# Encoder layer: bidirectional HGRN and gated delta mixers, then squared-ReLU MLP

A Trainium2 kernel in Tile, and a series of changes to it. Each change is traced through the code, then its result is given.

The kernel normalises 512 rows of `x`, transposes them into `hh` and `hl`, and projects them in column tiles; the projection matmuls are done as three products of split high and low parts. Generators such as `decays`, `delta_first`, `hgrn_head` and `delta_second` are run as jobs: `column_tile` takes four steps (`i` = 0 to 3), and each step calls `steps_after()` if it is set and then `advance()`, which calls `step()` on every running job. `delta_first` sends triangular blocks to the DRAM tile `m_sp`, `substitution` loads them into `Y`, inverts them on the Vector engine and writes `x_sp` and `xt_sp` for `delta_second`. Working tiles come from 20 slots of tag "w" and six PSUM banks of tag "mx"; PE instructions keep their written order, and dependencies between tiles are tracked in the order in which the code emits them. The mixed heads then go through `w_out`, a second norm, a squared-ReLU MLP and a final norm.

## The inputs

The reference program's inputs, by name, type and shape:

~~~text
x: float32 [1, 512, 2048]
norm1_w: float32 [1, 2048]
w_in: float32 [1, 2048, 9248]
hg_lb_logits_fwd: float32 [2, 1024]
hg_lb_logits_bwd: float32 [2, 1024]
hg_norm_w: float32 [1, 128]
gdn_conv_w: float32 [1, 4, 3072]
gdn_a_log: float32 [1, 2, 8]
gdn_dt_bias: float32 [1, 2, 8]
gdn_norm_w: float32 [1, 128]
w_out: float32 [1, 2048, 2048]
norm2_w: float32 [1, 2048]
w_mlp_in: float32 [1, 2048, 8192]
w_mlp_out: float32 [1, 8192, 2048]
final_norm_w: float32 [2048]
~~~

## The kernel

This version passes the check below. Parts that the changes do not touch are left out, as marked.

~~~python
from contextlib import ExitStack
import concourse.bass as bass
from concourse import mybir
from concourse._compat import with_exitstack
from concourse.masks import make_identity
F32 = mybir.dt.float32
F32R = mybir.dt.float32r
I32 = mybir.dt.int32
AF = mybir.ActivationFunctionType
ALU = mybir.AluOpType
AX = mybir.AxisListType
PSUM = bass.MemoryType.PSUM
DRAM = bass.MemoryType.DRAM
P = 128
T = 512
NT = T // P
D = 2048
KT = D // P
FF = 4 * D
HD = 128
NH = 8
EPS = 1e-6
BIG = 1e30
DK_SCALE = HD ** -0.5
HQ, HFF, HFB, HI, HG, GQ, GK, GV, GZ, GB = (i * 1024 for i in range(10))
@with_exitstack
def encoder_layer_kernel(ctx, tc, x, norm1_w, w_in, lb_fwd, lb_bwd, hg_norm_w, conv_w,
                         a_log, dt_bias, gdn_norm_w, w_out, norm2_w, w_mlp_in, w_mlp_out,
                         final_norm_w, out, dbg=None):
    nc = tc.nc
    act, dve, pool, pe, sp = nc.scalar, nc.vector, nc.gpsimd, nc.tensor, nc.sync
    x = x[0]
    w_in, w_out, w_mlp_in, w_mlp_out = w_in[0], w_out[0], w_mlp_in[0], w_mlp_out[0]
    out = out[0]
    def show(name, ap):
        if dbg and name in dbg:
            sp.dma_start(dbg[name], ap)
    def after(later, first):
        tc.add_manual_dep(getattr(later, "ins", later), getattr(first, "ins", first).name,
                          mybir.DependencyInfo(mybir.DependencyClass.NoSync, mybir.DependencyReason.DATA),
                          reason="issue order")
    const = ctx.enter_context(tc.tile_pool(name="const", bufs=1))
    big = ctx.enter_context(tc.tile_pool(name="big", bufs=1))
    wp = ctx.enter_context(tc.tile_pool(name="wp", bufs=1))
    small = ctx.enter_context(tc.tile_pool(name="small", bufs=2))
    psp = ctx.enter_context(tc.tile_pool(name="psp", bufs=2, space=PSUM))
    psm = ctx.enter_context(tc.tile_pool(name="psm", bufs=6, space=PSUM))
    dram = ctx.enter_context(tc.tile_pool(name="dram", bufs=1, space=DRAM))
    RAW_BUFS, HL_BUFS = 3, 3
    SUB_RATE = 800.0
    def bank(name):
        return psm.tile([P, 512], F32, tag="mx", name=name)
    def pbank(name):
        return psp.tile([P, 512], F32, tag="pj", name=name)
    def split(raw, name):
        wh = wp.tile([P, 1024], F32R, tag="wh", name="wh_" + name, bufs=HL_BUFS)
        wl = wp.tile([P, 1024], F32R, tag="wl", name="wl_" + name, bufs=HL_BUFS)
        act.activation(wh, raw, AF.Copy)
        dve.tensor_tensor(wl, raw, wh.bitcast(F32), ALU.subtract)
        return wh, wl
    def load_cols(w, k0, c0, name):
        with tc.high_priority():
            raw = wp.tile([P, 1024], F32, tag="raw", name="raw_" + name, bufs=RAW_BUFS)
            ld = sp.dma_start(raw.rearrange("p (k c) -> p k c", c=P),
                              w[k0 * P:(k0 + 8) * P, c0:c0 + P].rearrange("(k p) c -> p k c", p=P))
            if name.startswith("gk0"):
                after(ld, x_last)
            wh, wl = split(raw, name)
        return wh.rearrange("p (k c) -> p k c", c=P), wl.rearrange("p (k c) -> p k c", c=P)
    def load_rows(w, k0, c0, name):
        with tc.high_priority():
            raw = wp.tile([P, 1024], F32, tag="raw", name="raw_" + name, bufs=RAW_BUFS)
            sp.dma_start(raw.rearrange("p (k c) -> p k c", c=512),
                         w[k0 * P:(k0 + 2) * P, c0:c0 + 512].rearrange("(k p) c -> p k c", p=P))
            wh, wl = split(raw, name)
        return wh.rearrange("p (k c) -> p k c", c=512), wl.rearrange("p (k c) -> p k c", c=512)
    def mm3(ps, ah, al, bh, bl, start, stop):
        pe.matmul(ps, ah, bh, start=start, stop=False)
        pe.matmul(ps, ah, bl, start=False, stop=False)
        return pe.matmul(ps, al, bh, start=False, stop=stop)
    def project(w, c0, rh, rl, name, width=P, between=None):
        ps = pbank("pj_" + name)
        for half in range(2):
            if width == P:
                wh, wl = load_cols(w, half * 8, c0, f"{name}_{half}")
            else:
                with tc.high_priority():
                    raw = wp.tile([P, 1024], F32, tag="raw", name=f"raw_{name}_{half}", bufs=RAW_BUFS)
                    rv = raw.rearrange("p (k c) -> p k c", c=P)
                    pool.memset(rv, 0.0)
                    ld = sp.dma_start(rv[:, :, 0:width], w[half * 1024:(half + 1) * 1024,
                                                           c0:c0 + width].rearrange("(k p) c -> p k c", p=P))
                    after(ld, x_last)
                    wh, wl = split(raw, f"{name}_{half}")
                wh = wh.rearrange("p (k c) -> p k c", c=P)
                wl = wl.rearrange("p (k c) -> p k c", c=P)
            for quarter in range(2):
                for j in range(quarter * 4, quarter * 4 + 4):
                    k = half * 8 + j
                    if between is not None:
                        between(k)
                    mm3(ps, wh[:, j], wl[:, j], rh[:, k], rl[:, k], k == 0, k == KT - 1)
                yield ps
    x_in = [big.tile([P, 2, D], F32, tag=tg, name="x_" + tg) for tg in ("B00", "B10")]
# ... lines 105 to 110 left out
    ident = const.tile([P, P], F32, name="ident")
    make_identity(nc, ident)
    eps_c = const.tile([P, 1], F32, name="eps_c")
    dve.memset(eps_c, EPS)
    mhalf = const.tile([P, 1], F32, name="mhalf")
    dve.memset(mhalf, -0.5)
    phalf = const.tile([P, 1], F32, name="phalf")
    dve.memset(phalf, 0.5)
    vec = const.tile([P, 66], F32, name="vec")
    N1, N2, LBF, LBB, HGN, GDN = 0, 16, 32, 48, 64, 65
    ph1 = ExitStack()
    c1 = ph1.enter_context(tc.tile_pool(name="c1", bufs=1))
    wk = ph1.enter_context(tc.tile_pool(name="wk", bufs=1))
    WK_BUFS = 20
    def work(name):
        return wk.tile([P, 512], F32, tag="w", name=name, bufs=WK_BUFS)
    def v4(ap):
        return ap.rearrange("p (n t) -> p n t", t=P)
    convc = c1.tile([P, 96], F32, name="convc")
    lbc = c1.tile([P, 4, 8], F32, name="lbc")
# ... lines 131 to 144 left out
    def lower_bounds():
        mx = small.tile([P, 8], F32, name="lbmx")
        e0 = small.tile([P, 8], F32, name="lbe0")
        e1 = small.tile([P, 8], F32, name="lbe1")
# ... lines 149 to 159 left out
    hh = big.tile([P, KT, T], F32R, tag="A0", name="hh")
    hl = big.tile([P, KT, T], F32R, tag="A1", name="hl")
    def rms_scale(ss, n, width, name, post=None):
        r = small.tile([P, n], F32, name="rs_" + name, tag=f"rs{n}", bufs=4)
        dve.tensor_scalar(r, ss, 1.0 / width, EPS, ALU.mult, ALU.add)
        return r, pool.tensor_tensor(r, r, mhalf.to_broadcast([P, n]), ALU.pow)
    def row_norms():
        for t in range(NT):
            ss = small.tile([P, 4], F32, name=f"ss1_{t}", tag="ss1")
# ... lines 169 to 175 left out
            s1 = small.tile([P, 1], F32, name=f"s1_{t}", tag="s1")
            dve.tensor_reduce(s1, ss, AX.X, ALU.add)
            r, last_pow = rms_scale(s1, 1, D, f"n1_{t}")
            dve.tensor_scalar(xs[t], xs[t], r, None, ALU.mult)
        return last_pow
    def h_transposes(ks):
        bs = [bank(f"tr1_{k}") for k in ks]
        for t in range(NT):
            for k, ps in zip(ks, bs):
                pe.transpose(out=ps[:, t * P:(t + 1) * P], in_=xs[t][:, k * P:(k + 1) * P], identity=ident)
        for k, ps in zip(ks, bs):
            act.activation(hh[:, k], ps, AF.Copy, scale=vec[:, N1 + k:N1 + k + 1])
            dve.scalar_tensor_tensor(hl[:, k], ps, vec[:, N1 + k:N1 + k + 1], hh[:, k].bitcast(F32),
                                     ALU.mult, ALU.subtract)
    ctx.enter_context(tc.manual_schedule(engines={mybir.EngineType.PE}))
    with tc.high_priority():
        small_vectors()
        x_pow = row_norms()
    tris = v4(work("tris"))
    up, lo, zero = tris[:, 0], tris[:, 1], tris[:, 2]
    upi = c1.tile([P, P], I32, name="upi")
    loi = c1.tile([P, P], I32, name="loi")
    neg_up = c1.tile([P, P], F32, name="neg_up")
    neg_lo = c1.tile([P, P], F32, name="neg_lo")
    pos_lo = c1.tile([P, P], F32, name="pos_lo")
    rst = c1.tile([P, T], F32, name="rst")
    def tri(dst, src, fill, lower, strict=False):
        s = -1 if lower else 1
        pool.affine_select(dst, src, pattern=[[s, P]], compare_op=ALU.is_gt if strict else ALU.is_ge,
                           fill=fill, base=0, channel_multiplier=-s)
    one = c1.tile([P, P], F32, name="one")
    def masks():
        pool.memset(one, 1.0)
        pool.memset(zero, 0.0)
        tri(up, one, 0.0, False)
        tri(lo, one, 0.0, True)
        dve.tensor_copy(upi, up)
        dve.tensor_copy(loi, lo)
        tri(neg_up, zero, -BIG, False)
        tri(neg_lo, zero, -BIG, True)
        tri(pos_lo, zero, BIG, True)
        pool.memset(rst, 1.0)
        pool.memset(rst[:, 0:T:32], 0.0)
    masks()
    CF64, CF128, WBF, SFX, CB64, CB128, WAB, PFX, TOTF, TOTB = range(10)
    beta = c1.tile([P, NT, 16], F32, name="beta")
    cum = c1.tile([P, 10, NT, 8], F32, name="cum")
    gdec = c1.tile([P, 6, NT, 8], F32, name="gdec")
    EGF, EGB, KSF, KSB, DLF, DLB = range(6)
    gc_rows = dram.tile([16, T], F32, name="gc_rows")
    def decays():
        yield "ba"
        pba = banks_of.pop("ba")
        ba = work("ba")
        act.activation(ba[0:32, :], pba[0:32, :], AF.Copy)
        yield 1
        pn = bank("pban")
        for n in range(NT):
            pe.transpose(out=pn[:, n * 32:(n + 1) * 32], in_=ba[0:32, n * P:(n + 1) * P],
                         identity=ident[0:32, 0:32])
        nat = pn[:, 0:128].rearrange("p (n c) -> p n c", c=32)
        act.activation(beta, nat[:, :, 0:16], AF.Sigmoid)
        dtb = small.tile([P, 16], F32, name="dtb")
        nal = small.tile([P, 16], F32, name="nal")
        sp.dma_start(dtb, dt_bias.rearrange("o d h -> o (d h)").to_broadcast([P, 16]))
        sp.dma_start(nal, a_log.rearrange("o d h -> o (d h)").to_broadcast([P, 16]))
        ebase = small.tile([P, 1], F32, name="ebase")
        dve.memset(ebase, 2.718281828459045)
        after(pool.tensor_tensor(nal, ebase.to_broadcast([P, 16]), nal, ALU.pow), x_pow)
        tw = work("sp")
        t5 = tw[:, 0:5 * 64].rearrange("p (i n c) -> p i n c", i=5, c=16)
        xa, e, s, s2, acc = (t5[:, i] for i in range(5))
        b16 = dtb.unsqueeze(1).to_broadcast([P, NT, 16])
        dve.tensor_tensor(xa, nat[:, :, 16:32], b16, ALU.add)
        dve.tensor_scalar(e, xa, -1.0, None, ALU.mult)
        dve.tensor_tensor(e, e, xa, ALU.min)
        act.activation(e, e, AF.Exp)
        dve.tensor_scalar(s, e, 2.0, None, ALU.add)
        dve.reciprocal(s, s)
        dve.tensor_tensor(s, e, s, ALU.mult)
        dve.tensor_tensor(s2, s, s, ALU.mult)
        dve.tensor_scalar(acc, s2, 1.0 / 17, None, ALU.mult)
        for c in (15, 13, 11, 9, 7, 5, 3):
            dve.scalar_tensor_tensor(acc, acc, 1.0 / c, s2, ALU.add, ALU.mult)
        dve.scalar_tensor_tensor(acc, acc, 1.0, s, ALU.add, ALU.mult)
        dve.tensor_scalar(xa, xa, 0.0, None, ALU.max)
        dve.scalar_tensor_tensor(acc, acc, 2.0, xa, ALU.mult, ALU.add)
        dve.tensor_scalar(nal, nal, -1.0, None, ALU.mult)
        g = c1.tile([P, NT, 16], F32, name="g")
        dve.tensor_tensor(g, acc, nal.unsqueeze(1).to_broadcast([P, NT, 16]), ALU.mult)
        show("beta", beta.rearrange("p n c -> p (n c)"))
        show("g", g.rearrange("p n c -> p (n c)"))
        yield 4
        cw = [work("cm0"), work("cm1")]
        cm = [v4(cw[0])[:, i] for i in range(4)] + [v4(cw[1])[:, i] for i in range(4)]
        upb, lob, wbf, wab, ups, los = cm[:6]
        pool.tensor_copy(upb, up)
        pool.memset(upb[0:64, 64:128], 0.0)
        pool.tensor_copy(lob, lo)
        pool.memset(lob[64:128, 0:64], 0.0)
        tri(los, one, 0.0, True, strict=True)
        tri(ups, one, 0.0, False, strict=True)
        pool.tensor_copy(wbf, upb)
        pool.tensor_scalar(wbf[0:64, 0:64], los[0:64, 0:64], -1.0, None, ALU.mult)
        pool.tensor_copy(wab, lob)
        pool.tensor_scalar(wab[64:128, 64:128], ups[64:128, 64:128], -1.0, None, ALU.mult)
        pc = bank("pcum")
        for i, (m, d) in enumerate(((upb, 0), (up, 0), (wbf, 0), (los, 0), (lob, 1), (lo, 1), (wab, 1),
                                    (ups, 1), (one, 0), (one, 1))):
            pe.matmul(pc[:, i * 32:(i + 1) * 32], m, g[:, :, d * 8:(d + 1) * 8], start=True, stop=True)
        dve.tensor_copy(cum, pc[:, 0:320].rearrange("p (i n h) -> p i n h", i=10, h=8))
        for i, j in ((EGF, CF128), (EGB, CB128), (KSF, SFX), (KSB, PFX), (DLF, TOTF), (DLB, TOTB)):
            act.activation(gdec[:, i], cum[:, j], AF.Exp)
# ... lines 289 to 297 left out
    def conv_silu(ps, ch, name):
        y = work("cv_" + name)
        w = [convc[:, 24 * j + ch:24 * j + ch + 1] for j in range(4)]
        act.activation(y, ps, AF.Copy, scale=w[2])
        dve.scalar_tensor_tensor(y[:, 2:T], ps[:, 0:T - 2], w[0], y[:, 2:T], ALU.mult, ALU.add)
        dve.scalar_tensor_tensor(y[:, 1:T], ps[:, 0:T - 1], w[1], y[:, 1:T], ALU.mult, ALU.add)
        dve.scalar_tensor_tensor(y[:, 0:T - 1], ps[:, 1:T], w[3], y[:, 0:T - 1], ALU.mult, ALU.add)
        act.activation(y, y, AF.Silu)
        return y
    k_sp = dram.tile([NH, P, T], F32, name="k_sp")
    m_sp = dram.tile([P, 64, 64], F32, name="m_sp")
    c_sp = dram.tile([2, NH, NT, 64, 64], F32, name="c_sp")
    x_sp = dram.tile([P, 64, 64], F32, name="x_sp")
    xt_sp = dram.tile([P, 64, 64], F32, name="xt_sp")
    ccol = c1.tile([P, 2, NT, 8], F32, name="ccol")
    ssk = c1.tile([P, NT, 8], F32, name="ssk")
    def bcast_rows(d, h, name):
        gb = work(name)
        sp.dma_start(gb, gc_rows[d * 8 + h:d * 8 + h + 1, :].to_broadcast([P, T]))
        return gb
    def decay_matrix(gb, wa, wb, mask, sign, h):
        for n in range(NT):
            for half, w in ((0, wa), (1, wb)):
                c = n * P + half * 64
                dve.scalar_tensor_tensor(gb[:, c:c + 64], gb[:, c:c + 64], cum[:, w, n, h:h + 1],
                                         mask[:, half * 64:half * 64 + 64], ALU.subtract, ALU.add)
        act.activation(gb, gb, AF.Exp, scale=sign)
    def delta_first(h):
        yield f"gk{h}"
        k = conv_silu(banks_of.pop(f"gk{h}"), NH + h, f"k{h}")
        sp.dma_start(k_sp[h], k)
        yield 2
        yield ("decays",)
        gbs = [bcast_rows(d, h, f"gb1_{d}_{h}") for d in range(2)]
        decay_matrix(gbs[0], CF128, CF64, pos_lo, -1.0, h)
        decay_matrix(gbs[1], WAB, CB64, neg_lo, 1.0, h)
        yield 2
        G = bank(f"G{h}")
        for n in range(NT):
            c = slice(n * P, (n + 1) * P)
            pe.matmul(G[:, c], k[:, c], k[:, c], start=True, stop=True)
        junk = work(f"junk{h}")
        for n in range(NT):
            c = slice(n * P, (n + 1) * P)
            dve.scalar_tensor_tensor(junk[:, c], G[:, c], 1.0, ident, ALU.mult, ALU.mult,
                                     accum_out=ssk[:, n, h:h + 1])
        rk2 = small.tile([P, NT], F32, name=f"rk2_{h}", tag="rk2")
        dve.tensor_scalar(rk2, ssk[:, :, h], EPS, None, ALU.add)
        dve.reciprocal(rk2, rk2)
        nck = small.tile([P, 2, NT], F32, name=f"nck_{h}", tag="nck")
        for d in range(2):
            dve.tensor_tensor(ccol[:, d, :, h], beta[:, :, d * 8 + h], rk2, ALU.mult)
            dve.tensor_scalar(nck[:, d], ccol[:, d, :, h], -1.0, None, ALU.mult)
        for d in range(2):
            gb = gbs[d]
            for n in range(NT):
                c = slice(n * P, (n + 1) * P)
# ... lines 355 to 362 left out
    def substitution():
        Y = big.tile([P, 64, 64], F32, tag="B10", name="Y")
        prod = wk.tile([P, 1024], F32, name="prod")
        with tc.high_priority():
            sp.dma_start(Y[0:64], m_sp[0:64])
            sp.dma_start(Y[64:128], m_sp[64:128])
        for j in range(1, 63):
            n = 63 - j
            pv = prod[:, 0:n * j].rearrange("p (i c) -> p i c", c=j)
            dve.tensor_tensor(pv, Y[:, j:j + 1, 0:j].to_broadcast([P, n, j]),
                              Y[:, j + 1:64, j:j + 1].to_broadcast([P, n, j]), ALU.mult)
            dve.tensor_tensor(Y[:, j + 1:64, 0:j], Y[:, j + 1:64, 0:j], pv, ALU.add)
            yield 2 * (n * j + 70)
        pool.memset(Y.rearrange("p r c -> p (r c)")[:, 0:4096:65], 1.0)
        sp.dma_start(x_sp, Y)
        for q in range(8):
            xt = work(f"xt{q}")
            xv = xt.rearrange("p (c r) -> p c r", r=64)
            act.activation(xv, Y[:, :, q * 8:(q + 1) * 8].rearrange("p r c -> p c r"), AF.Copy)
            sp.dma_start(xt_sp[:, q * 8:(q + 1) * 8, :], xv)
        yield 0
    mixh = big.tile([P, NH, T], F32, tag="B00", name="mixh")
    def head_norm(o, qcol, wcol, dst, name):
        o4 = v4(o)
        ss = small.tile([P, NT], F32, name="oss_" + name, tag="oss")
# ... lines 388 to 390 left out
        r = small.tile([P, NT], F32, name="orr_" + name, tag="orr")
        if qcol is None:
            dve.tensor_scalar(r, ss, DK_SCALE * DK_SCALE / HD, EPS, ALU.mult, ALU.add)
            pool.tensor_tensor(r, r, mhalf.to_broadcast([P, NT]), ALU.pow)
            dve.tensor_scalar(r, r, DK_SCALE, None, ALU.mult)
        else:
            dve.tensor_tensor(r, qcol, qcol, ALU.mult)
            dve.tensor_tensor(r, r, ss, ALU.mult)
            dve.tensor_scalar(r, r, 1.0 / HD, EPS, ALU.mult, ALU.add)
            pool.tensor_tensor(r, r, mhalf.to_broadcast([P, NT]), ALU.pow)
            dve.tensor_tensor(r, r, qcol, ALU.mult)
        dve.tensor_tensor(v4(on), o4, r.unsqueeze(2).to_broadcast([P, NT, P]), ALU.mult)
        yield 3
        act.activation(dst, transpose4(on, "on_" + name), AF.Copy, scale=wcol)
    def transpose4(src, name):
        pt = bank("tr_" + name)
        for n in range(NT):
            pe.transpose(out=pt[:, n * P:(n + 1) * P], in_=src[:, n * P:(n + 1) * P], identity=ident)
        return pt
    amf = c1.tile([P, NT, P], F32, name="amf")
    amb = c1.tile([P, NT, P], F32, name="amb")
    pool.memset(amf, 0.0)
    pool.memset(amb, 0.0)
    def b32(ap):
        return ap.rearrange("p (b j) -> p b j", j=32)
    def pairs(ap, j):
        return ap.rearrange("p (m two j) -> p m two j", two=2, j=j)
    class Direction:
        pass
    def hgrn_gates(h, d, pf, q):
        lbv, oml = lbc[:, 2 * d, h:h + 1], lbc[:, 2 * d + 1, h:h + 1]
        s1, s2 = work(f"s1_{d}_{h}"), work(f"s2_{d}_{h}")
        act.activation(s1, pf, AF.Sigmoid)
        act.activation(s2, pf, AF.Sigmoid, scale=-1.0)
        act.activation(s1, s1, AF.Ln, scale=oml, bias=lbv)
        c, cr, cl = work(f"c_{d}_{h}"), work(f"cr_{d}_{h}"), work(f"cl_{d}_{h}")
        if d == 0:
            dve.tensor_tensor_scan(c, rst, s1, 0.0, ALU.mult, ALU.add)
        else:
            dve.tensor_tensor_scan(c[:, ::-1], rst, s1[:, ::-1], 0.0, ALU.mult, ALU.add)
        ref = 15 if d == 0 else 16
        last = 31 if d == 0 else 0
        c32 = b32(c)
        dve.tensor_tensor(b32(cr), c32, c32[:, :, ref:ref + 1].to_broadcast([P, 16, 32]), ALU.subtract)
        dve.tensor_tensor(b32(cl), c32, c32[:, :, last:last + 1].to_broadcast([P, 16, 32]), ALU.subtract)
        r = Direction()
        r.d = d
        r.first, r.second = (0, 1) if d == 0 else (1, 0)
        r.dl32 = small.tile([P, 16], F32, name=f"dl32_{d}_{h}", tag="dl32", bufs=4)
        act.activation(s1, cr, AF.Exp)
        act.activation(cr, cr, AF.Exp, scale=-1.0)
        act.activation(cl, cl, AF.Exp, scale=-1.0)
        act.activation(r.dl32, c32[:, :, last], AF.Exp)
        act.activation(c, c, AF.Exp)
        dve.tensor_tensor(s1, q, s1, ALU.mult)
        dve.scalar_tensor_tensor(cr, s2, oml, cr, ALU.mult, ALU.mult)
        dve.tensor_tensor(c, q, c, ALU.mult)
        dve.scalar_tensor_tensor(cl, s2, oml, cl, ALU.mult, ALU.mult)
        r.qp, r.kp, r.qi, r.ks = s1, cr, c, cl
        return r
    def hgrn_extend(h, r, size, dl, name):
        n = T // (2 * size)
        dl2 = dl.rearrange("p (m two) -> p m two", two=2)
        qv, kv = pairs(r.qi, size), pairs(r.ks, size)
        dve.tensor_tensor(qv[:, :, r.second], qv[:, :, r.second],
                          dl2[:, :, r.first:r.first + 1].to_broadcast([P, n, size]), ALU.mult)
        dve.tensor_tensor(kv[:, :, r.first], kv[:, :, r.first],
                          dl2[:, :, r.second:r.second + 1].to_broadcast([P, n, size]), ALU.mult)
        out_dl = small.tile([P, n], F32, name=f"{name}_{r.d}_{h}", tag=name, bufs=4)
        dve.tensor_tensor(out_dl, dl2[:, :, 0], dl2[:, :, 1], ALU.mult)
        return out_dl
    def hgrn_scores_32(h, r):
        r.A = bank(f"A_{r.d}_{h}")
        for n in range(NT):
            b = n * P
            pe.matmul(r.A[:, b:b + P], r.kp[:, b:b + P], r.qp[:, b:b + P], start=True, stop=True)
            for a in range(2):
                s0, t0 = 64 * a + 32 * r.first, 64 * a + 32 * r.second
                pe.matmul(r.A[s0:s0 + 32, b + t0:b + t0 + 32], r.ks[:, b + s0:b + s0 + 32],
                          r.qi[:, b + t0:b + t0 + 32], start=True, stop=True)
        r.dl64 = hgrn_extend(h, r, 32, r.dl32, "dl64")
    def hgrn_scores_64(h, r):
        s0, t0 = 64 * r.first, 64 * r.second
        for n in range(NT):
            b = n * P
            pe.matmul(r.A[s0:s0 + 64, b + t0:b + t0 + 64], r.ks[:, b + s0:b + s0 + 64],
                      r.qi[:, b + t0:b + t0 + 64], start=True, stop=True)
        dve.copy_predicated((amf, amb)[r.d], (upi, loi)[r.d].unsqueeze(1).to_broadcast([P, NT, P]), v4(r.A))
        r.dl128 = hgrn_extend(h, r, 64, r.dl64, "dl128")
    def hgrn_states(h, r, v):
        KV = bank(f"KV_{r.d}_{h}")
# ... lines 482 to 487 left out
        for n in order:
            c = slice(n * P, (n + 1) * P)
            if prev is None:
                act.activation(r.S[:, c], KV[:, c], AF.Copy)
            else:
                dve.scalar_tensor_tensor(r.S[:, c], r.S[:, prev], r.dl128[:, n:n + 1], KV[:, c], ALU.mult, ALU.add)
            prev = c
    def hgrn_keys(h, r):
        kps = transpose4(r.ks, f"ks_{r.d}_{h}")
        r.kn = work(f"kn_{r.d}_{h}")
        act.activation(r.kn, kps, AF.Copy)
    def hgrn_head(h):
        yield f"hq{h}"
        pq = banks_of.pop(f"hq{h}")
        q = work(f"hq{h}")
        act.activation(q, pq, AF.Sigmoid)
        dve.tensor_tensor(q, q, pq, ALU.mult)
        yield f"hff{h}"
        f = hgrn_gates(h, 0, banks_of.pop(f"hff{h}"), q)
        yield f"hfb{h}"
        b = hgrn_gates(h, 1, banks_of.pop(f"hfb{h}"), q)
        yield 1
        hgrn_scores_32(h, f)
        yield 1
        hgrn_scores_64(h, f)
        yield f"hi{h}"
        vT = work(f"vT{h}")
        act.activation(vT, banks_of.pop(f"hi{h}"), AF.Copy)
        hgrn_keys(h, f)
        hgrn_scores_32(h, b)
        yield 1
        v = work(f"vn{h}")
        act.activation(v, transpose4(vT, f"v{h}"), AF.Copy)
        hgrn_scores_64(h, b)
        yield 1
        hgrn_states(h, f, v)
        yield 1
        hgrn_keys(h, b)
        at = work(f"at{h}")
        dve.tensor_tensor(v4(at), amf, amb, ALU.add)
        yield 1
        hgrn_states(h, b, v)
        yield 1
        o = bank(f"o{h}")
        for n in range(NT):
            c = slice(n * P, (n + 1) * P)
            pe.matmul(o[:, c], at[:, c], v[:, c], start=(n == 0), stop=False, skip_group_check=True)
            if n > 0:
                pe.matmul(o[:, c], f.qi[:, c], f.S[:, (n - 1) * P:n * P], start=False, stop=(n == 3),
                          skip_group_check=True)
        yield 1
        for n in range(NT - 1):
            c = slice(n * P, (n + 1) * P)
            pe.matmul(o[:, c], b.qi[:, c], b.S[:, (n + 1) * P:(n + 2) * P], start=False, stop=True,
                      skip_group_check=True)
        yield from head_norm(o, None, vec[:, HGN:HGN + 1], mixh[:, h], f"hg{h}")
        yield 0
    def delta_second(h):
        k = work(f"kr{h}")
        sp.dma_start(k, k_sp[h])
        tf = wk.tile([P, NT, P], F32, name=f"tf{h}", tag="tf", bufs=2)
        tb = wk.tile([P, NT, P], F32, name=f"tb{h}", tag="tb", bufs=2)
        pool.memset(tf[64:128, :, 0:64], 0.0)
        pool.memset(tb[0:64, :, 64:128], 0.0)
        ex = wk.tile([P, NT, 64], F32, name=f"ex{h}", tag="ex", bufs=1)
        cc = wk.tile([P, 2, NT, 64], F32, name=f"cc{h}", tag="cc", bufs=1)
# ... lines 554 to 577 left out
        ksf, ksb = work(f"ksf{h}"), work(f"ksb{h}")
        col4 = lambda ap: ap.unsqueeze(2).to_broadcast([P, NT, P])
        dve.tensor_tensor(v4(ksf), v4(kps), col4(gdec[:, KSF, :, h]), ALU.mult)
        dve.tensor_tensor(v4(ksb), v4(kps), col4(gdec[:, KSB, :, h]), ALU.mult)
        cols = small.tile([P, 6, NT], F32, name=f"cols{h}", tag="cols")
        rk, irk, af, cef, ceb, rq = (cols[:, i] for i in range(6))
        dve.tensor_scalar(rk, ssk[:, :, h], EPS, None, ALU.add)
        pool.tensor_tensor(irk, rk, phalf.to_broadcast([P, NT]), ALU.pow)
        pool.tensor_tensor(rk, rk, mhalf.to_broadcast([P, NT]), ALU.pow)
        dve.tensor_tensor(af, beta[:, :, h], rk, ALU.mult)
        dve.scalar_tensor_tensor(cef, ccol[:, 0, :, h], -1.0, gdec[:, EGF, :, h], ALU.mult, ALU.mult)
# ... lines 589 to 598 left out
        yield f"gv{h}"
        vT = conv_silu(banks_of.pop(f"gv{h}"), 2 * NH + h, f"v{h}")
        Pt = bank(f"Pt{h}")
        for n in range(NT):
# ... lines 603 to 612 left out
        dve.tensor_scalar(rq, pss[:, 0:NT], EPS, None, ALU.add)
        pool.tensor_tensor(rq, rq, mhalf.to_broadcast([P, NT]), ALU.pow)
        dve.tensor_scalar(rq, rq, DK_SCALE, None, ALU.mult)
        vps = transpose4(vT, f"gv{h}")
# ... lines 617 to 623 left out
        S = [None, None]
        for i in range(NT):
            R, V, cs = [None, None], [None, None], [None, None]
            for d in range(2):
# ... lines 628 to 635 left out
                R[d] = wk.tile([P, P], F32, name=f"R{d}_{i}_{h}", tag="R", bufs=3)
# ... lines 637 to 642 left out
            for d in range(2):
                n = i if d == 0 else NT - 1 - i
                pe.matmul(stb[d][:, 256:384], (tf, tb)[d][:, n], R[d], start=True, stop=True)
                V[d] = wk.tile([P, P], F32, name=f"V{d}_{i}_{h}", tag="V", bufs=3)
                act.activation(V[d], stb[d][:, 256:384], AF.Copy, scale=1.0 if d == 0 else cb[:, n:n + 1])
            yield 1
            if i < NT - 1:
                for d in range(2):
# ... lines 651 to 653 left out
                    Sn = wk.tile([P, P], F32, name=f"S{d}_{i}_{h}", tag="S", bufs=5)
# ... lines 655 to 660 left out
            for d in range(2):
                pe.matmul(o[:, cs[d]], (df, db)[d][:, cs[d]], V[d], start=(i == 0 and d == 0), stop=True,
                          skip_group_check=True)
            if i < NT - 1:
# ... lines 665 to 671 left out
    def gate(name, dst):
        yield name
        pz = banks_of.pop(name)
        s = work("gt_" + name)
        act.activation(s, pz, AF.Silu)
        yield ("head", name)
        dve.tensor_tensor(dst(), dst(), s, ALU.mult)
        yield 0
    banks_of, done, mix = {}, set(), {}
    running = []
    class Job:
        def __init__(self, gen, name):
            self.gen, self.name, self.wait, self.need = gen, name, 0, None
        def step(self):
            if self.need is not None:
                if self.need not in done:
                    return True
                self.need = None
            elif self.wait > 0:
                self.wait -= 1
                if self.wait > 0:
                    return True
            y = next(self.gen, None)
            if y is None or y == 0:
                done.add(("end", self.name))
                return False
            if isinstance(y, int):
                self.wait = y
            else:
                self.need = y if isinstance(y, str) else ("end", GATED[y[1]] if len(y) == 2 else y[0])
                if self.need in done:
                    return self.step()
            return True
    def advance():
        for job in list(running):
            if not job.step():
                running.remove(job)
    def start(gen, name):
        job = Job(gen, name)
        running.append(job)
        if not job.step():
            running.remove(job)
    def column_tile(name, c0, width=P, between=None):
        for i, ps in enumerate(project(w_in, c0, hh, hl, name, width, between)):
            if i == 3:
                banks_of[name] = ps
                done.add(name)
            if steps_after is not None:
                steps_after()
            advance()
    GATED = {}
    for h in range(NH):
        GATED[f"gg{h}"] = f"hgrn{h}"
        GATED[f"gz{h}"] = f"delta{h}"
    steps_after = None
    start(decays(), "decays")
    with tc.high_priority():
        h_transposes(range(0, 6))
    column_tile("ba", GB, 32, lambda k: h_transposes([k + 5]) if 0 < k < 11 else None)
    lower_bounds()
    show("hh", hh.bitcast(F32).rearrange("p k t -> p (k t)"))
    for h in range(NH):
        start(delta_first(h), f"first{h}")
        column_tile(f"gk{h}", GK + h * P)
    sub = substitution()
    budget = [0.0]
    def substitute():
        budget[0] += SUB_RATE
        while budget[0] > 0:
            c = next(sub, None)
            if c is None:
                return
            budget[0] -= c
    for h in range(NH):
        start(hgrn_head(h), f"hgrn{h}")
        for nm, c0 in (("hq", HQ), ("hff", HFF), ("hfb", HFB), ("hi", HI)):
            column_tile(f"{nm}{h}", c0 + h * P)
            if h == 0 and nm == "hq":
                steps_after = substitute
    for _ in sub:
        pass
    steps_after = None
    mix["g"] = big.tile([P, NH, T], F32, tag="B10", name="mixg")
    gates = [(f"gg{h}", HG + h * P, lambda h=h: mixh[:, h]) for h in range(NH)]
    gates += [(f"gz{h}", GZ + h * P, lambda h=h: mix["g"][:, h]) for h in range(NH)]
    LATE = 5
    def one_gate():
        nm, c0, dst = gates.pop(0)
        start(gate(nm, dst), nm)
        column_tile(nm, c0)
    early = len(gates) - LATE
    for h in range(NH):
        start(delta_second(h), f"delta{h}")
        column_tile(f"gq{h}", GQ + h * P)
        column_tile(f"gv{h}", GV + h * P)
        while early > 0 and len(gates) - LATE > early * (NH - 1 - h) // NH:
            one_gate()
    while gates:
        one_gate()
# ... lines 771 to 774 left out
    mh = big.tile([P, KT, T], F32R, tag="A0", name="mh")
    ml = big.tile([P, KT, T], F32R, tag="A1", name="ml")
    for k in range(KT):
        src = mixh[:, k] if k < NH else mix["g"][:, k - NH]
        act.activation(mh[:, k], src, AF.Copy)
        dve.tensor_tensor(ml[:, k], src, mh[:, k].bitcast(F32), ALU.subtract)
    ph1.close()
    ph2 = ctx.enter_context(tc.tile_pool(name="ph2", bufs=1))
    h2h = ph2.tile([P, KT, T], F32R, name="h2h")
    h2l = ph2.tile([P, KT, T], F32R, name="h2l")
    x2 = [big.tile([P, 2, D], F32, tag=tg, name="x2_" + tg) for tg in ("B00", "B10")]
    def x2v(t, g):
        return x2[t // 2][:, t % 2, g * 512:(g + 1) * 512]
    ss2 = const.tile([P, NT, 4], F32, name="ss2")
    ss3 = const.tile([P, NT, 4], F32, name="ss3")
    r2 = const.tile([P, NT], F32, name="r2")
    def h2_tile(k):
        g, j = k // 4, k % 4
        pt = (pbank if k < 12 else bank)(f"tr2_{k}")
        for t in range(NT):
            pe.transpose(out=pt[:, t * P:(t + 1) * P], in_=x2v(t, g)[:, j * P:(j + 1) * P], identity=ident)
        act.activation(h2h[:, k], pt, AF.Copy, scale=vec[:, N2 + k:N2 + k + 1])
        dve.scalar_tensor_tensor(h2l[:, k], pt, vec[:, N2 + k:N2 + k + 1], h2h[:, k].bitcast(F32),
                                 ALU.mult, ALU.subtract)
# ... lines 799 to 802 left out
    for g in range(4):
        banks = [bank(f"wo_{g}_{t}") for t in range(NT)]
        for kk in range(KT // 2):
            wh, wl = load_rows(w_out, kk * 2, g * 512, f"wo{g}_{kk}")
            for j in range(2):
                k = kk * 2 + j
                for t in range(NT):
                    mm3(banks[t], mh[:, k, t * P:(t + 1) * P], ml[:, k, t * P:(t + 1) * P], wh[:, j], wl[:, j],
                        k == 0, k == KT - 1)
            if g > 0 and kk % 2 == 1:
                h2_tile((g - 1) * 4 + kk // 2)
        for t in range(NT):
            dve.tensor_tensor(x2v(t, g), x2v(t, g), banks[t], ALU.add)
            jk = ph2.tile([P, 512], F32, tag="xr", name=f"jk_{g}_{t}", bufs=2)
# ... lines 817 to 822 left out
    FB = 8
    NB = FF // (FB * P)
    def hidden(hid, f, pa, name):
        rl = ph2.tile([P, T], F32, tag="rl", name="rl" + name, bufs=2)
        act.activation(rl, pa, AF.Relu)
        dve.tensor_tensor(rl, rl, rl, ALU.mult)
        act.activation(hid[:, 0, f], rl, AF.Copy)
        dve.tensor_tensor(hid[:, 1, f], rl, hid[:, 0, f].bitcast(F32), ALU.subtract)
    def finish(fb, g, t, ps):
        dve.scalar_tensor_tensor(x2v(t, g), ps, r2[:, t:t + 1], x2v(t, g), ALU.mult, ALU.add)
        if fb == NB - 1:
            jk = ph2.tile([P, 512], F32, tag="xr", name=f"jk3_{g}_{t}", bufs=2)
            act.activation(jk, x2v(t, g), AF.Square, accum_out=ss3[:, t, g:g + 1])
    def last_norm(t):
        s3 = small.tile([P, 1], F32, name=f"s3_{t}", tag="s3")
        dve.tensor_reduce(s3, ss3[:, t], AX.X, ALU.add)
        r, _ = rms_scale(s3, 1, D, f"n3_{t}")
        for i in range(2):
            xv = x2[t // 2][:, t % 2, i * 1024:(i + 1) * 1024]
            dve.scalar_tensor_tensor(xv, xv, r, fw[i], ALU.mult, ALU.mult)
            sp.dma_start(out[t * P:(t + 1) * P, i * 1024:(i + 1) * 1024], xv)
    def hid_mm(ps, hid, f, t, wh, wl):
        c = slice(t * P, (t + 1) * P)
        mm3(ps, hid[:, 0, f, c], hid[:, 1, f, c], wh, wl, f == 0, f == FB - 1)
    for fb in range(NB):
        hid = big.tile([P, 2, FB, T], F32R, tag=f"A{fb % 2}", name=f"hid{fb}")
# ... lines 849 to 861 left out
        for g in range(4):
            if fb == NB - 1 and g == 3:
                break
            banks = [bank(f"mo{fb}_{g}_{t}") for t in range(NT)]
# ... lines 866 to 872 left out
    wlast = big.tile([P, 2, FB, 512], F32R, tag=f"A{NB % 2}", name="wlast")
    for kk in range(FB // 2):
        k0 = (NB - 1) * FB + kk * 2
        raw = wp.tile([P, 1024], F32, tag="raw", name=f"raw_last{kk}", bufs=RAW_BUFS)
# ... lines 877 to 881 left out
    fw = [wp.tile([P, 1024], F32, tag="raw", name=f"fw{i}", bufs=RAW_BUFS) for i in range(2)]
    for i in range(2):
        sp.dma_start(fw[i], final_norm_w[i * 1024:(i + 1) * 1024].unsqueeze(0).to_broadcast([P, 1024]))
    for t in range(NT):
        ps = bank(f"last{t}")
# ... lines 887 to 890 left out
_INS = ['x', 'norm1_w', 'w_in', 'hg_lb_logits_fwd', 'hg_lb_logits_bwd', 'hg_norm_w', 'gdn_conv_w',
        'gdn_a_log', 'gdn_dt_bias', 'gdn_norm_w', 'w_out', 'norm2_w', 'w_mlp_in', 'w_mlp_out', 'final_norm_w']
_OUTS = [((1, 512, 2048), 'float32')]
def kernel(**inputs):
# ... lines 895 to 901 left out
    for name in _INS:
        a = _np.ascontiguousarray(inputs[name])
        arrays[f"in_{name}_dram"] = a
        args.append(nc.dram_tensor(f"in_{name}_dram", a.shape, _mybir.dt.from_np(a.dtype), kind="ExternalInput").ap())
    for i, (shape, dtype) in enumerate(_OUTS):
        dt = _mybir.dt.from_np(_np.dtype(dtype))
        args.append(nc.dram_tensor(f"out_{i}_dram", shape, dt, kind="ExternalOutput").ap())
# ... lines 909 to 911 left out
    got = tuple(r.results[0][f"out_{i}_dram"] for i in range(len(_OUTS)))
    return got[0]
~~~

## The check

Each version is built for the chip and then run in the instruction-level simulator with its race detector on. The run must end, and the outputs must be finite and agree with the reference within bounds. A version can fail by a data race (a PSUM bank conflict among them), a semaphore race, a deadlock, NaN or inf, wrong values, a read of memory that it has not written, or a refusal by the build. The simulator fills memory that was never written with NaN and refuses most reads of bytes that still belong to an earlier tile. Tile gives a tile its slot at its first write; tiles of one tag take their slots in the order in which the code first writes them, while other ready work may be reordered; a deadlock over slots is found when the kernel is built.

## Change 1, to the kernel above

~~~diff
--- before.py
+++ after.py
@@ -331,7 +331,7 @@
         gbs = [bcast_rows(d, h, f"gb1_{d}_{h}") for d in range(2)]
         decay_matrix(gbs[0], CF128, CF64, pos_lo, -1.0, h)
         decay_matrix(gbs[1], WAB, CB64, neg_lo, 1.0, h)
-        yield 2
+        yield 3
         G = bank(f"G{h}")
         for n in range(NT):
             c = slice(n * P, (n + 1) * P)
@@ -513,9 +513,9 @@
         yield f"hi{h}"
         vT = work(f"vT{h}")
         act.activation(vT, banks_of.pop(f"hi{h}"), AF.Copy)
-        hgrn_keys(h, f)
         hgrn_scores_32(h, b)
         yield 1
+        hgrn_keys(h, f)
         v = work(f"vn{h}")
         act.activation(v, transpose4(vT, f"v{h}"), AF.Copy)
         hgrn_scores_64(h, b)
@@ -746,8 +746,6 @@
         start(hgrn_head(h), f"hgrn{h}")
         for nm, c0 in (("hq", HQ), ("hff", HFF), ("hfb", HFB), ("hi", HI)):
             column_tile(f"{nm}{h}", c0 + h * P)
-            if h == 0 and nm == "hq":
-                steps_after = substitute
     for _ in sub:
         pass
     steps_after = None
~~~

The change lengthens `delta_first`'s pause before `G`, moves `hgrn_keys(h, f)` one step later, and leaves the whole of `substitution` to the loop that follows the `hgrn_head` column tiles. Two things are to be checked: whether `hgrn_keys(h, f)` still writes `r.kn` before `hgrn_states(h, f, v)` reads it, and whether the `xt` tiles can obtain "w" slots while the last `hgrn_head` is unfinished.

`hgrn_keys(h, f)` transposes `f.ks` and copies the bank into `f.kn`; `hgrn_states(h, f, v)` is called one `yield 1` later in the same generator. The call now stands behind `hgrn_scores_32(h, b)`, whose `hgrn_extend` writes `b.qi`, `b.ks` and a new `dl64` tile, but not `f.ks`. The last write to `f.ks` is in `hgrn_scores_64(h, f)`, before `yield f"hi{h}"`. The keys are therefore unchanged, and `f.kn` is emitted ahead of its reader, so the tracked dependency orders the two.

`for _ in sub:` is reached after step `i` = 3 of `hi7`. Head 7 then has five "w" tiles with readers still to be written: `f.qi`, `f.ks`, `b.qi`, `b.ks` and `vT`. The eight `xt` tiles make 13 of `WK_BUFS = 20`, and each is released by a copy and a DMA emitted right behind it.

The load of `m_sp` also moves. With `yield 3`, head 7 reaches `G` at the first step of `hff0`, the second of 32 column tiles; the load follows all 32, so the stores are in front of it.

Verdict: it passes the check.

Result: the version passed the check.

## Change 2, to the kernel above

~~~diff
--- before.py
+++ after.py
@@ -746,8 +746,6 @@
         start(hgrn_head(h), f"hgrn{h}")
         for nm, c0 in (("hq", HQ), ("hff", HFF), ("hfb", HFB), ("hi", HI)):
             column_tile(f"{nm}{h}", c0 + h * P)
-            if h == 0 and nm == "hq":
-                steps_after = substitute
     for _ in sub:
         pass
     steps_after = None
~~~

The change stops setting `steps_after` to `substitute` after the first `hq` tile, so all of `substitution` is emitted in the loop after the `hgrn_head` column tiles. Two things are to be checked: whether the `xt` tiles find "w" slots beside those the last `hgrn_head` still holds, and whether `mixg` takes tag `B10` only after the last reads of `Y`.

Step `i` = 3 of `hi7` is the last before `for _ in sub:`. In it head 7 writes `vT`, makes `f.kn` through `hgrn_keys(h, f)` and runs `hgrn_scores_32(h, b)`. The "w" tiles with readers still to be written are `f.qi`, `f.kn`, `b.qi`, `b.ks` and `vT`; the last reads of `f.ks`, `b.qp` and `b.kp` are already emitted. Five and the eight `xt` tiles make 13 of 20, and each `xt` is freed by its own copy and DMA.

The last accesses of `Y` are `sp.dma_start(x_sp, Y)` and the eight `act.activation(xv, ...)` copies, all inside the generator that the loop exhausts. `mixg` is created after the loop, on tag `B10` of a pool with `bufs=1`. Its slot is taken at its first write, which must wait for the release of `Y`, and that release depends on every accessor.

The load of `m_sp` only moves later, from the first step of `hff0` to the end of the loop. The `delta_first` jobs advance at the same steps, so every store ahead of it stays ahead.

Verdict: it passes the check.

Result: the version passed the check.

## Change 3, on top of change 1

~~~diff
--- before.py
+++ after.py
@@ -241,7 +241,7 @@
         sp.dma_start(nal, a_log.rearrange("o d h -> o (d h)").to_broadcast([P, 16]))
         ebase = small.tile([P, 1], F32, name="ebase")
         dve.memset(ebase, 2.718281828459045)
-        after(pool.tensor_tensor(nal, ebase.to_broadcast([P, 16]), nal, ALU.pow), x_pow)
+        pool.tensor_tensor(nal, ebase.to_broadcast([P, 16]), nal, ALU.pow)
         tw = work("sp")
         t5 = tw[:, 0:5 * 64].rearrange("p (i n c) -> p i n c", i=5, c=16)
         xa, e, s, s2, acc = (t5[:, i] for i in range(5))
@@ -326,7 +326,6 @@
         yield f"gk{h}"
         k = conv_silu(banks_of.pop(f"gk{h}"), NH + h, f"k{h}")
         sp.dma_start(k_sp[h], k)
-        yield 2
         yield ("decays",)
         gbs = [bcast_rows(d, h, f"gb1_{d}_{h}") for d in range(2)]
         decay_matrix(gbs[0], CF128, CF64, pos_lo, -1.0, h)
@@ -736,12 +735,15 @@
     sub = substitution()
     budget = [0.0]
     def substitute():
+        if any(("end", f"first{h}") not in done for h in range(NH)):
+            return
         budget[0] += SUB_RATE
         while budget[0] > 0:
             c = next(sub, None)
             if c is None:
                 return
             budget[0] -= c
+    steps_after = substitute
     for h in range(NH):
         start(hgrn_head(h), f"hgrn{h}")
         for nm, c0 in (("hq", HQ), ("hff", HFF), ("hfb", HFB), ("hi", HI)):
~~~

The change drops the issue-order edge on the `nal` power and `delta_first`'s two-step pause before its wait on `decays`, and runs `substitute` at each `hgrn_head` step once every `delta_first` has ended. Two things are to be checked: whether the guard keeps the load of `Y` behind every store into `m_sp`, and whether the `nal` power is ordered after its inputs' writes without the edge.

`Job.step` adds `("end", self.name)` only when a generator returns or yields 0, and its `False` takes the job out of `running`; nothing of that `delta_first` is emitted afterwards. `substitute` returns before `budget[0] += SUB_RATE` until all eight such entries exist. The first `next(sub, None)`, which emits the two loads of `m_sp`, thus follows every store, and the tracked dependency makes the load wait for their completion. The unguarded `for _ in sub:` stands where the version it starts from emitted the load, with each `delta_first` pausing two steps more. `yield ("decays",)` remains, so `bcast_rows` still follows the end of `decays`.

`nal` is written by the DMA of `a_log`, and `ebase` by `dve.memset`, both above the power in `decays`. These are ordinary read-after-write pairs and receive semaphore waits. The removed edge was `NoSync`, an issue order against `x_pow`, whose result `r` under tag `rs1` the power neither reads nor writes. `dve.tensor_scalar(nal, nal, -1.0, None, ALU.mult)` is held behind the power by `nal` itself.

Verdict: it passes the check.

Result: the version passed the check.

## Change 4, to the kernel above

~~~diff
--- before.py
+++ after.py
@@ -742,6 +742,7 @@
             if c is None:
                 return
             budget[0] -= c
+    steps_after = substitute
     for h in range(NH):
         start(hgrn_head(h), f"hgrn{h}")
         for nm, c0 in (("hq", HQ), ("hff", HFF), ("hfb", HFB), ("hi", HI)):
~~~

The change sets `steps_after` to `substitute` before the `hgrn_head` loop, so `substitution` starts during the first `hq` column tile rather than after it. Two things are to be checked: whether `Y` can take its tag `B10` slot after the last use of the `x_in` tile there, and whether every `delta_first` has stored into `m_sp` before the load into `Y` is emitted.

`Y` and the second `x_in` tile share tag `B10` of `big`, which has `bufs=1`. The transposes of the input rows are all emitted by the end of the "ba" tile: `k` 0 to 5 in the first `h_transposes` call, 6 to 15 through `between`. They precede `gk0`, so for its slot the first write of `Y` waits for a release whose accessors are already emitted, and the slot is obtainable.

For `m_sp`, `substitute` now runs at step `i` = 0 of `hq0`, and `column_tile` calls `steps_after()` before `advance()`. Its first `next(sub, None)` emits both loads into `Y`. Head 6 reached `G` at the last step of `gk7`. Head 7 at that step ran `conv_silu`, stored `k` into `k_sp` and met `yield 2`; it emits `bcast_rows` at step 1 of `hq0` and, after the second `yield 2`, reaches `G` at step 3. No printed line before `G` stores into `m_sp`.

Head 7's store is thus emitted after the load and is ordered behind it. The load reads head 7's blocks of `m_sp` unwritten, and the simulator has filled them with NaN.

Verdict: it produces NaN or inf.

Result: the version produced NaN or inf.

~~~text
NonfiniteError: m_sp_212 has 32768 nan elements, 12.5%
~~~
